# A change to a kernel

A Trainium2 kernel in Tile. Each change is traced through the code before it is run; then its result is given, and at the end why.

## The inputs

From the reference program:

~~~python
D_MODEL = 1024
BATCH = 1
SEQ = 1024
DEPTH = 1
PLE_DIM = 256
HEAD_DIM = 64
DIFF_HEADS = 4
DIFF_QK = 2 * HEAD_DIM
DIFF_V = 2 * HEAD_DIM
DIFF_WIDTH = DIFF_HEADS * DIFF_V
DIL_HEADS = 8
DIL_WIDTH = DIL_HEADS * HEAD_DIM
DIL_PATTERNS = ((128, 1), (512, 4), (2048, 16))
MIX_WIDTH = DIFF_WIDTH + DIL_WIDTH
Q_BLOCK = 128
NORM_EPS = 1e-6
MASK_VALUE = -1e30
IN_SPLIT_SIZES = (
    DIFF_HEADS * DIFF_QK,
    DIFF_HEADS * DIFF_QK,
    DIFF_WIDTH,
    DIL_WIDTH,
    DIL_WIDTH,
    DIL_WIDTH,
    MIX_WIDTH,
)
IN_WIDTH = sum(IN_SPLIT_SIZES)
IN_SPLIT_IDX = tuple(int(v) for v in np.cumsum(IN_SPLIT_SIZES)[:-1])
kernel_name = "hymba_diff_dilated_alibi_ple_encoder"
_drawn_inputs = setup_inputs
def setup_inputs(seed: int = 0) -> dict:
    key = jax.random.key(seed)
    ks = jax.random.split(key, 20)
    f32 = jnp.float32
    def gain(k, n):
        return 1.0 + 0.02 * jax.random.normal(k, (DEPTH, n), f32)
    return {
        "x": jax.random.normal(ks[0], (BATCH, SEQ, D_MODEL), f32),
        "p": jax.random.normal(ks[1], (DEPTH, BATCH, SEQ, PLE_DIM), f32),
        "mix_norm_g": gain(ks[2], D_MODEL),
        "w_in": jax.random.normal(ks[3], (DEPTH, D_MODEL, IN_WIDTH), f32) * D_MODEL ** -0.5,
        "diff_q_norm_g": gain(ks[4], HEAD_DIM),
        "diff_k_norm_g": gain(ks[5], HEAD_DIM),
        "lambda_q1": 0.1 * jax.random.normal(ks[6], (DEPTH, HEAD_DIM), f32),
        "lambda_k1": 0.1 * jax.random.normal(ks[7], (DEPTH, HEAD_DIM), f32),
        "lambda_q2": 0.1 * jax.random.normal(ks[8], (DEPTH, HEAD_DIM), f32),
        "lambda_k2": 0.1 * jax.random.normal(ks[9], (DEPTH, HEAD_DIM), f32),
        "diff_sub_norm_g": gain(ks[10], DIFF_V),
        "dil_q_norm_g": gain(ks[11], HEAD_DIM),
        "dil_k_norm_g": gain(ks[12], HEAD_DIM),
        "w_out": jax.random.normal(ks[13], (DEPTH, MIX_WIDTH, D_MODEL), f32) * MIX_WIDTH ** -0.5,
        "ple_norm_g": gain(ks[14], D_MODEL),
        "w_ple_gate": jax.random.normal(ks[15], (DEPTH, D_MODEL, D_MODEL), f32) * D_MODEL ** -0.5,
        "w_ple_proj": jax.random.normal(ks[16], (DEPTH, PLE_DIM, D_MODEL), f32) * PLE_DIM ** -0.5,
    }
def setup_inputs(seed=0):
    import zlib
    import numpy as np
    out = dict(_drawn_inputs(seed))
    spreads = {}
    factors = {'mix_norm_g': 4.633,
     'diff_q_norm_g': 8.0,
     'diff_k_norm_g': 8.0,
     'lambda_q1': 7.445,
     'lambda_k2': 8.0,
     'diff_sub_norm_g': 24.464,
     'dil_q_norm_g': 8.0,
     'dil_k_norm_g': 8.0,
     'ple_norm_g': 200.0,
     'p': 3.675,
     'w_ple_gate': 5.254,
     'w_ple_proj': 3.681}
    for name, (base, spread) in spreads.items():
        noise = np.random.default_rng([zlib.crc32(name.encode()), seed]).standard_normal(out[name].shape)
        drawn = base * np.exp(spread * noise) if base else spread * noise
        out[name] = __import__('jax').numpy.asarray(drawn.astype(out[name].dtype))
    for name, factor in factors.items():
        out[name] = (out[name] * factor).astype(out[name].dtype)
    return out
~~~

## The kernel

This version passes the check below. Parts that the changes do not touch are left out, as marked.

~~~python
from contextlib import ExitStack
import concourse.bass as bass
import concourse.tile as tile
from concourse import mybir
from concourse.masks import make_identity
from concourse._compat import with_exitstack
F32 = mybir.dt.float32
F32R = mybir.dt.float32r
F16 = mybir.dt.float16
I32 = mybir.dt.int32
AF = mybir.ActivationFunctionType
ALU = mybir.AluOpType
AX = mybir.AxisListType
PSUM = bass.MemoryType.PSUM
DRAM = bass.MemoryType.DRAM
P = 128
S = 1024
D = 1024
NT = 8
EPS = 1e-6
LAM_INIT = 0.2
BIG = 3.0e38
LD_EARLY = 3000
ZW_EARLY = 500
ZP = (5, 5)
Z_PRO = 64
ZP_LATE = 300
Z_ORDER = (0, 1, 4, 5, 6, 7, 2, 3)
WARM = 12
R_PRI = 200
F_PRI = 200
K_PRI = 200
MU = "GVVGGVGV"
MAN3 = 'PAGDS'
MAN2 = "PG"
ENG = {"P": mybir.EngineType.PE, "D": mybir.EngineType.DVE, "A": mybir.EngineType.Activation, "G": mybir.EngineType.Pool, "S": mybir.EngineType.SP}
W2_ENG = "VGVG"
MU2 = "GGGV"
OUT_AT = 2
SUM_AT = 12
SPLIT_AT = 6
TURN_WAIT = 5
FOLD_AT = 1
CL_AT = {(1, 3): (0, 1), (0, 0): (2,)}
LAG = 2
AHEAD = 2
FS = (1, 4, 3)
FILL0 = 55
BITS = 2
Y_IN = {22: (0, 0), 23: (0, 1), 24: (1, 0), 25: (1, 1), 29: (2, 0), 30: (2, 1)}
ZW_AT = 13
Y_AT = (5, 9, 21)
Y_FIRST = (11, 15, 21)
JOIN_AT = 20
GATE_AT = 8
GATE_Y = 5
ZS_AT = 3
YS_AT = 3
SPLIT_Y = 3
ZT = ((6, 8), (4, 8), (6, 8), (6, 10), (6, 40))
C_G1, C_G2, C_BQ, C_BK, C_DQ, C_DK, C_SUB = 0, 8, 16, 17, 18, 19, 20
NVEC = 21
@with_exitstack
def tile_hybrid_layer(ctx: ExitStack, tc, xT, w_att, w_z, w_o, w_g, w_p, pT, vec, lamv, tdil, tdiff, outT):
    nc = tc.nc
    V, A, G, T = nc.vector, nc.scalar, nc.gpsimd, nc.tensor
    cst = ctx.enter_context(tc.tile_pool(name="cst", bufs=1, reuse_waits="tile"))
    drm = ctx.enter_context(tc.tile_pool(name="drm", bufs=1, space=DRAM))
    small = ctx.enter_context(tc.tile_pool(name="small", bufs=2, reuse_waits="tile"))
    ident = cst.tile([P, P], F32, name="ident")
    make_identity(nc, ident)
    ones = cst.tile([P, 1], F32, name="ones")
    V.memset(ones, 1.0)
    warm = cst.tile([P, 1], F32, name="warm")
    A.activation(warm, ones, AF.Exp)
    vec_sb = cst.tile([P, NVEC], F32, name="vec_sb")
    nc.sync.dma_start(vec_sb, vec)
    qgain = cst.tile([P, 2], F32, name="qgain")
    V.tensor_scalar_mul(qgain[:, 0:1], vec_sb[:, C_BQ : C_BQ + 1], -0.125)
    V.tensor_scalar_mul(qgain[:, 1:2], vec_sb[:, C_DQ : C_DQ + 1], -0.125)
    neglam = cst.tile([P, 1], F32, name="neglam")
    rstd = cst.tile([P, NT], F32, name="rstd")
    r2 = cst.tile([P, NT], F32, name="r2")
    def newton_start(y, a):
        V.tensor_scalar(out=y.bitcast(I32), in0=a.bitcast(I32), scalar1=1, scalar2=None, op0=ALU.arith_shift_right)
        yield
        V.tensor_scalar(out=y.bitcast(I32), in0=y.bitcast(I32), scalar1=-1.0, scalar2=float(0x5F3759DF), op0=ALU.mult, op1=ALU.add)
        yield
    def newton_steps(y, a, tmp, steps=3):
        yield from newton_start(y, a)
        for _ in range(steps):
            V.tensor_tensor(out=tmp, in0=y, in1=y, op=ALU.mult)
            yield
            V.scalar_tensor_tensor(out=tmp, in0=tmp, scalar=-0.5, in1=a, op0=ALU.mult, op1=ALU.mult)
            yield
            V.scalar_tensor_tensor(out=y, in0=tmp, scalar=1.5, in1=y, op0=ALU.add, op1=ALU.mult)
            yield
    def newton(y, a, tmp):
        for _ in newton_steps(y, a, tmp):
            pass
    qk_d = {n: drm.tile([4, P, 2, S], F32, name=f"{n}_d") for n in ("bq", "bk", "dq", "dk")}
    bv_d = drm.tile([S, 8, 128], F32, name="bv_d")
    dv_d = drm.tile([S, 4, 256], F32, name="dv_d")
    zs_d = drm.tile([3, P, S], F32, name="zs_d")
    rs_d = drm.tile([NT, P], F32, name="rs_d")
    st_d = drm.tile([4, 8, S], F32, name="st_d")
    f_d = drm.tile([2, 8, S], F32, name="f_d")
    split_last = {}
    def split(hi, lo, src, engine=None):
        A.copy(hi, src)
        engine = engine or V
        split_last[engine is G] = engine.tensor_sub(lo, src, hi.bitcast(F32)).ins
    def pool(name, bufs=1, **kw):
        return tc.tile_pool(name=name, bufs=bufs, reuse_waits="tile", **kw)
    for side, n in (("left", 40), ("right", 120)):
        pad = ctx.enter_context(pool(f"pad_{side}", side=side)).tile([P, n], F32, name=f"pad_{side}")
        G.memset(pad[:, 0:1], 0.0)
    stats = cst.tile([P, 4, 64], F32, name="stats")
    hpool = ctx.enter_context(pool("hpool"))
    def h_tile(name):
        return hpool.tile([P, S], F32R, tag="h", bufs=16, name=name)
    h_hi, h_lo = {}, {}
    for d in range(8):
        h_hi[d], h_lo[d] = h_tile(f"h_hi_{d}"), h_tile(f"h_lo_{d}")
    def load_parts(q, k, nq, nk, ft, rows):
        for a in range(2):
            half = slice(64 * a, 64 * a + 64)
            nc.sync.dma_start(q[half].bitcast(F32), qk_d[nq][ft, rows, a, :])
            nc.sync.dma_start(k[half].bitcast(F32), qk_d[nk][ft, rows, :, :])
    def qk_scale(n):
        return {"bq": qgain[:, 0:1], "dq": qgain[:, 1:2], "bk": vec_sb[:, C_BK : C_BK + 1], "dk": vec_sb[:, C_DK : C_DK + 1]}[n]
    def qk_factor(n, ss, g, tiles=range(NT)):
        ts_, m = slice(tiles[0], tiles[-1] + 1), len(tiles)
        name = f"{n}_{tiles[0]}"
        fac = small.tile([P, NT, g], F32, tag="fac", name=f"fac_{name}")
        tmp = small.tile([P, NT, g], F32, tag="factmp", name=f"factmp_{name}")
        ssn = small.tile([P, NT, g], F32, tag="facs", name=f"facs_{name}")
        V.tensor_mul(ssn[:, ts_], ss[:, ts_], r2[:, ts_, None].broadcast_to([P, m, g]))
        V.tensor_scalar(out=ssn[:, ts_], in0=ssn[:, ts_], scalar1=1.0 / 64, scalar2=EPS, op0=ALU.mult, op1=ALU.add)
        newton(fac[:, ts_], ssn[:, ts_], tmp[:, ts_])
        V.tensor_mul(fac[:, ts_], fac[:, ts_], rstd[:, ts_, None].broadcast_to([P, m, g]))
        return fac
    with ExitStack() as pa:
        wpr = pa.enter_context(pool("wpr"))
        wp = pa.enter_context(pool("wp"))
        rw = pa.enter_context(pool("rw"))
        px = ExitStack()
        xp = px.enter_context(pool("xp"))
        ps_mm = [pa.enter_context(pool(f"ps_mm{n}", n, space=PSUM)) for n in (2, 4)]
        ps_t = pa.enter_context(pool("ps_t1", 2, space=PSUM))
        acc = xp.tile([P, S], F32, name="acc")
        CH = ["bq", "bk"]
        COL = [0, 512, 1024]
        def eng1(k):
            return G if k == "G" else V
        def w_raw(c, b):
            return wpr.tile([P, 2, 512], F32, tag="wraw", bufs=4, name=f"wr_{c}_{b}")
        def w_split(src, name):
            wh = wp.tile([P, 512], F32R, tag="whi", bufs=13, name=f"wh_{name}")
            wl = wp.tile([P, 512], F32R, tag="wlo", bufs=13, name=f"wl_{name}")
            split(wh, wl, src)
            return wh, wl
        def x_tile(name):
            return xp.tile([P, 512], F32, tag="x", bufs=7, name=name)
        def cut_tile(name):
            return up.tile([P, 512], F32R, tag="cut", bufs=5, name=name)
        def finish_v(t, ps):
            for half in range(2):
                vt = cut_tile(f"bv_{t}_{half}").rearrange("p (h a w) -> p h a w", a=2, w=64)
                v = ps[:, half * 256 : half * 256 + 256].rearrange("p (h w) -> p h w", w=64)
                A.activation(vt[:, :, 0, :], v, AF.Copy, scale=rstd[:, t : t + 1])
                V.scalar_tensor_tensor(out=vt[:, :, 1, :], in0=v, scalar=rstd[:, t : t + 1], in1=vt[:, :, 0, :].bitcast(F32), op0=ALU.mult, op1=ALU.subtract)
                nc.sync.dma_start(bv_d[t * P : (t + 1) * P, half * 4 : half * 4 + 4].rearrange("t h w -> t (h w)"), vt.rearrange("p h a w -> p (h a w)").bitcast(F32))
        def qk_sums(c, t, raw, ss):
            sq = up.tile([P, 512], F32, tag="sq", bufs=2, name=f"sq_{c}_{t}")
            A.activation(sq, raw, AF.Square)
            V.reduce_sum(ss[:, t, :], sq.rearrange("p (g w) -> p g w", g=8), axis=AX.X)
        def qk_finish(c, raws, ss, tiles):
# ... lines 179 to 181 left out
            for i, t in enumerate(tiles):
# ... lines 183 to 185 left out
                tp = ps_t.tile([P, 4, P], F32, tag="t", name=f"tp_{n}_{t}")
# ... lines 187 to 194 left out
        pw = ps_t.tile([P, 4, P], F32, tag="t", name="warm_up")
        for n in range(WARM):
            T.matmul(pw[:, 0, :], ident, ident, start=True, stop=True)
        def mm(ps, t, d, w):
            ts_ = slice(t * P, (t + 1) * P)
            wh, wl = w
            T.matmul(ps, h_hi[d][:, ts_], wh, start=(d == 0), stop=False)
            T.matmul(ps, h_hi[d][:, ts_], wl, start=False, stop=False)
            T.matmul(ps, h_lo[d][:, ts_], wh, start=False, stop=(d == 7))
        ps0 = [ps_mm[t > 1].tile([P, 512], F32, tag="mm", name=f"mm_0_{t}") for t in range(6)]
        ps0 += [ps_t.tile([P, 512], F32, tag="t", name=f"mm_0_{t}") for t in (6, 7)]
        wr0 = {}
        for d in range(8):
# ... lines 208 to 211 left out
            for half in range(2):
# ... lines 213 to 223 left out
                else:
                    sqx = xp.tile([P, 512], F32, tag="sq", bufs=2, name=f"sqx_{d}_{half}")
# ... lines 226 to 229 left out
        lam_all = xp.tile([P, 512], F32, tag="s1", bufs=1, name="lam_all")
# ... lines 231 to 234 left out
        lsum = small.tile([P, 2], F32, name="lsum")
# ... lines 236 to 241 left out
        with tc.high_priority(offset=R_PRI):
            pst = ps_t.tile([P, 4, P], F32, tag="t", name="tp_ms")
# ... lines 244 to 246 left out
            ms = small.tile([P, NT], F32, name="ms")
            mst = small.tile([P, NT], F32, name="mst")
# ... lines 249 to 253 left out
        def rows(c, t, ps, ss):
            raw = rw.tile([P, 512], F32, tag="raw", bufs=14, name=f"raw_{c}_{t}")
            A.copy(raw, ps)
            qk_sums(c, t, raw, ss)
            return raw
        ss = small.tile([P, NT, 8], F32, tag="ss", name="ss_0")
        raws = {t: rows(0, t, ps0[t], ss) for t in range(NT)}
        def load_chunk(c):
            wr = [w_raw(c, b) for b in range(4)]
            for b in range(4):
                nc.sync.dma_start(wr[b], w_att[2 * b * P : (2 * b + 2) * P, COL[c] : COL[c] + 512].rearrange("(a p) n -> p a n", p=P))
            return wr
        def chunk(c, wr, done):
            ws = [w_split(wr[d // 2][:, d % 2, :], f"{c}_{d}") for d in range(8)]
            for t in range(NT):
                ps = ps_mm[t % 3 > 0].tile([P, 512], F32, tag="mm", name=f"mm_{c}_{t}")
                for d in range(8):
                    mm(ps, t, d, ws[d])
                done(t, ps)
# ... lines 273 to 276 left out
        ss1 = small.tile([P, NT, 8], F32, tag="ss", name="ss_1")
        raws1 = {}
        def done_k(t, ps):
            raws1[t] = rows(1, t, ps, ss1)
            if t % 4 == 3:
                with tc.high_priority(offset=K_PRI):
                    qk_finish(1, raws1, ss1, (0, 1, 2, 3) if t == 3 else (4, 5, 6, 7))
        chunk(1, wr1, done_k)
        pst2 = ps_t.tile([P, 4, P], F32, tag="t", name="tp_rs")
        T.transpose(pst2[0:NT, 0, :], rstd, ident)
        rrow = small.tile([P, P], F32, tag="row", name="rrow")[0:NT, :]
# ... lines 288 to 290 left out
    o_d = drm.tile([2, 4, P, S], F32, name="o_d")
    with ExitStack() as pb:
# ... lines 293 to 308 left out
        waiting = []
        chain = []
        turns, turns_done = [], []
        def turn_part():
            if turns and next(turns[0], "end") == "end":
                turns.pop(0)
                turn_part()
        def bit(n=1):
            for _ in range(n):
                if chain and next(chain[0], "end") == "end":
                    chain.pop(0)
        def proj():
            wr, ws = {}, {}
            def load_w(c, d):
                wr[c, d] = wpr.tile([P, 512], F32, tag="wraw", bufs=4, name=f"w2r_{c}_{d}")
                nc.sync.dma_start(wr[c, d], w_att[d * P : (d + 1) * P, 1536 + c * 512 : 2048 + c * 512])
            def split_w(c, d):
                wh = wph.tile([P, 512], F32R, tag="whi", bufs=8, name=f"w2h_{c}_{d}")
                wl = wpl.tile([P, 512], F32R, tag="wlo", bufs=8, name=f"w2l_{c}_{d}")
                split(wh, wl, wr.pop((c, d)), G if c and W2_ENG[d % 4] == "G" else V)
                ws[c, d] = wh, wl
                n = 8 * c + d + 4
                if n < 24:
                    load_w(*divmod(n, 8))
            def v_out(t, ps):
                for a in range(2):
                    vt = aq.tile([P, 2, 2, P], F32R, tag="qkhi" if a else "qklo", bufs=2, name=f"v2_{t}_{a}")
                    v = ps[:, a * 256 : a * 256 + 256].rearrange("p (h w) -> p h w", w=P)
                    A.activation(vt[:, :, 0, :], v, AF.Copy, scale=rstd[:, t : t + 1])
                    V.scalar_tensor_tensor(out=vt[:, :, 1, :], in0=v, scalar=rstd[:, t : t + 1], in1=vt[:, :, 0, :].bitcast(F32), op0=ALU.mult, op1=ALU.subtract)
                    nc.sync.dma_start(dv_d[t * P : (t + 1) * P, 2 * a : 2 * a + 2].rearrange("t h w -> t (h w)"), vt.rearrange("p h a w -> p (h a w)").bitcast(F32))
            def rows_out(c, t, ps, ss, raws):
                g = 2 * c + t // 4
                assert 4 * g + t % 4 < 6 or divmod(4 * g + t % 4 - 6, 4) in turns_done
                raw = ap_.tile([P, 512], F32, tag="raw", bufs=6, name=f"raw2_{c}_{t}")
                A.copy(raw, ps)
                sq = ap_.tile([P, 512], F32, tag="sq", bufs=1, name=f"sq2_{c}_{t}")
                G.tensor_mul(sq, raw, raw)
                raws.append((raw, sq))
            def rows_sum(t, ss, raws):
                V.reduce_sum(ss[:, t % 4, :], raws[t % 4][1].rearrange("p (g w) -> p g w", g=8), axis=AX.X)
            def scale(g, ss, raws):
                n, ts_ = ("dq", "dk")[g // 2], slice(4 * (g % 2), 4 * (g % 2) + 4)
                fac, ssn, tmp = (small.tile([P, 4, 8], F32, tag=k, name=f"{k}_{n}{g}") for k in ("fac", "facs", "factmp"))
# ... lines 353 to 377 left out
            def cut(g, p_, fh, tp):
                n, t0 = ("dq", "dk")[g // 2], 512 * (g % 2) + 256 * p_
                gain = qk_scale(n)
                tv = tp.rearrange("p f a w -> p f (a w)")
                hi, lo = (aq.tile([P, 2, 256], F32R, tag=f"qk{k}", bufs=2, name=f"{k}2_{g}_{p_}_{fh}") for k in ("hi", "lo"))
                A.activation(hi, tv, AF.Copy, scale=gain)
                V.scalar_tensor_tensor(out=lo, in0=tv, scalar=gain, in1=hi.bitcast(F32), op0=ALU.mult, op1=ALU.subtract)
                for s_, tl in enumerate((hi, lo)):
                    nc.sync.dma_start(qk_d[n][2 * fh : 2 * fh + 2, :, s_, t0 : t0 + 256].rearrange("f p t -> p f t"), tl.bitcast(F32))
            def turned(g, raws):
                for _ in range(TURN_WAIT):
                    yield
                for p_ in range(2):
                    for fh in range(2):
                        tp = ps_t.tile([P, 2, 2, P], F32, tag="t", name=f"tp2_{g}_{p_}_{fh}")
# ... lines 393 to 405 left out
            for c in range(3):
                for t in range(8):
                    if c < 2 and t % 4 == 0:
                        ss, raws = small.tile([P, 4, 8], F32, tag="ss", name=f"ss2_{c}_{t}"), []
                    ps = ps_m.tile([P, 512], F32, tag="m", name=f"mm2_{c}_{t}")
# ... lines 411 to 431 left out
        def filler(n):
            for _ in range(n):
                next(fill, None)
                for w in list(waiting):
                    w[0] -= 1
                    if w[0] == 0:
                        waiting.remove(w)
                        w[1]()
        kn = np_.tile([P, 2, S + 128], F32R, name="kn")
        vn = np_.tile([P, 9, P], F32R, name="vn")
# ... lines 442 to 446 left out
        def load_qk(h):
            if h > 7:
                return
            ft, rows = h // 2, slice(64 * (h % 2), 64 * (h % 2) + 64)
            qn[h] = np_.tile([P, S], F32R, tag="qn", name=f"qn_{h}")
            load_parts(qn[h], kn[:, :, 64 : 64 + S], "bq", "bk", ft, rows)
            tb[h, 0] = tbp.tile([P, 768], F32, tag="tb1", bufs=1, name=f"tb1_{h}")
            nc.sync.dma_start(tb[h, 0], tdil[h][:, 0:768])
        def load_v(h):
            if h > 7:
                return
            nc.sync.dma_start(vn[64:128, 0, :].bitcast(F32), bv_d[0:64, h, :])
            nc.sync.dma_start(vn[:, 1:8, :].bitcast(F32), bv_d[64 : 64 + 7 * P, h, :].rearrange("(j p) w -> p j w", p=P))
            nc.sync.dma_start(vn[0:64, 8, :].bitcast(F32), bv_d[S - 64 : S, h, :])
            vc[h] = bpa.tile([P, 4, 2, P], F32R, tag="vc", bufs=2, name=f"vc_{h}")
            for r in range(4):
                nc.sync.dma_start(vc[h][:, r].bitcast(F32), bv_d[:, h, :].rearrange("(a p r) w -> r p a w", a=2, r=4)[r])
        def load_t(h):
            if h > 7:
                return
            tb[h, 1] = tbq.tile([P, 384], F32, tag="tb2", bufs=1, name=f"tb2_{h}")
            nc.sync.dma_start(tb[h, 1], tdil[h][:, 768:1152])
        def classes(h, part):
            if part == 0:
                qc[h] = cq.tile([P, 4, 256], F32R, tag="qc", name=f"qc_{h}")
                kc[h] = cq.tile([P, 2, 4, 256], F32R, tag="kc", name=f"kc_{h}")
                G.tensor_copy(qc[h], qn[h].bitcast(F32).rearrange("p (j r) -> p r j", r=4))
            else:
                src = kn[:, part - 1, 64 : 64 + S].bitcast(F32).rearrange("p (j r) -> p r j", r=4)
                (V if h == 0 or part == 1 else G).tensor_copy(kc[h][:, part - 1], src)
# ... lines 477 to 479 left out
        def scores(i):
# ... lines 481 to 483 left out
            ps = ps_s.tile([P, 2, 256], F32, tag="s", name=f"s{kind}_{h}_{u}")
            sp = bpa.tile([P, 2, 256], F32, tag="sp", bufs=4, name=f"e{kind}_{h}_{u}")
# ... lines 486 to 492 left out
        def column(i, a):
            h, kind, u = units[i]
            return 16 * u + 2 * h + a if kind else 8 * h + 2 * u + a
        def table(i, a):
            h, kind, u = units[i]
            o = 128 - a * P if kind else 256 if (u, a) == (0, 0) else 512 if (u, a) == (3, 1) else 0
            return tb[h, kind][:, o : o + 256]
        def least(i):
            if i >= last or units[i][1:] == (0, 4):
                return
            kind = units[i][1]
            sp, ps = es[i]
            for a in range(2):
                col = column(i, a)
                V.tensor_tensor_reduce(out=sp[:, a, :], in0=ps[:, a, :], in1=table(i, a), scale=1.0, scalar=BIG, op0=ALU.add, op1=ALU.min, accum_out=stats[:, 2 * kind, col : col + 1])
        def exps(i):
            if i >= last or units[i][1:] == (0, 4):
                return
            kind = units[i][1]
            sp, _ = es[i]
            for a in range(2):
                col = column(i, a)
                A.activation(sp[:, a, :], sp[:, a, :], AF.Exp, bias=stats[:, 2 * kind, col : col + 1], scale=-1.0, accum_out=stats[:, 2 * kind + 1, col : col + 1])
        def turn(i):
            h, kind, u = units[i]
            pt = ps_t.tile([P, 4, P], F32, tag="t", name=f"t{kind}_{h}_{u}")
            ph = bpb.tile([P, 4, P], F32R, tag="ph", bufs=3, name=f"ph{kind}_{h}_{u}")
            pl = bp.tile([P, 4, P], F32R, tag="pl", bufs=3, name=f"pl{kind}_{h}_{u}")
# ... lines 521 to 539 left out
        def turn_lo(i):
            pt, ph, pl, nb = pts.pop(i)
            V.tensor_sub(pl[:, nb, :], pt[:, nb, :], ph[:, nb, :].bitcast(F32))
            pvs[i] = ph, pl
        def fold(i, po, cols, dsts):
            h, kind, u = units[i]
            own = slice(64 * (h % 2), 64 * (h % 2) + 64)
            other = slice(64 - 64 * (h % 2), 128 - 64 * (h % 2))
            tmp = bp.tile([P, 512], F32, tag="fold", bufs=2, name=f"f{kind}_{h}_{u}")
            A.copy(tmp[own, cols], po[other, cols])
            for dst, cs in dsts:
                V.tensor_add(dst[own], po[own, cs], tmp[own, cs])
        def values(i):
# ... lines 553 to 556 left out
            if u == 0:
                oo[h, kind] = bpb.tile([P, S], F32, tag="os", bufs=2, name=f"oo{kind}_{h}")
            out = oo[h, kind]
            ph, pl = pvs.pop(i)
            if kind:
                if u % 2 == 0:
                    pos[0] = ps_o.tile([P, 512], F32, tag="o", name=f"o2_{h}_{u}")
# ... lines 564 to 572 left out
            else:
                for a in range(2 if u < 4 else 1):
                    j = 2 * u + a
                    if j % 3 == 0:
                        pos[0] = ps_o.tile([P, 512], F32, tag="o", name=f"o1_{h}_{j}")
# ... lines 578 to 586 left out
        def fold1(i, j, po, out, own):
            h = units[i][0]
            if j == 2:
                fold(i, po, slice(128, 512), [(out[:, 0:384], slice(128, 512))])
                return
            if j == 5:
                extras[h] = bp.tile([P, 2, P], F32, tag="extra", bufs=1, name=f"extra_{h}")
            m, w = (0, 384) if j == 5 else (1, 256)
            fold(i, po, slice(0, 128 + w), [(out[:, 384 * (m + 1) : 384 * (m + 1) + w], slice(128, 128 + w)), (extras[h][:, m, :], slice(0, 128))])
            cs = slice(384 * (m + 1) - 128, 384 * (m + 1))
            G.tensor_add(out[own, cs], out[own, cs], extras[h][own, m, :])
# ... lines 598 to 601 left out
                values(i - LAG)
                filler(FS[2])
                return
            h, kind, u = units[i]
            scores(i + AHEAD)
            filler(FS[0])
            least(i + AHEAD)
            bit(2)
            turn(i)
            if (kind, u) in CL_AT and 0 < h + kind < 8:
                for part in CL_AT[kind, u]:
                    classes(h + kind, part)
            exps(i + AHEAD)
            filler(FS[1])
            turn_lo(i)
            bit(2)
            turn_part()
            values(i - LAG)
            turn_part()
            bit(2)
            filler(FS[2] - i % 2)
            if (kind, u) == (0, 1):
                load_qk(h + 1)
            if kind and u == LAG - 1:
                load_v(h + 1)
            if (kind, u) == (1, 3 - AHEAD + 1):
                load_t(h + 1)
        filler(1)
        load_qk(0)
        load_v(0)
        load_t(0)
        filler(FILL0 - 1)
        with tc.manual_schedule(engines={ENG[e] for e in MAN2}):
            for part in range(3):
                classes(0, part)
            for i in range(AHEAD):
                scores(i)
                least(i)
                exps(i)
            for i in range(last + LAG + FOLD_AT + 1):
                step(i)
            filler(10000)
            bit(100)
            while turns:
                turn_part()
    a_d = drm.tile([3, P, S], F32, name="a_d")
    yd_d = drm.tile([6, 2, P, 2, 512], F32, name="yd_d")
    ah = ctx.enter_context(pool("ah", side="right"))
    ps_z = ctx.enter_context(pool("ps_z", 2, space=PSUM))
    ps_t = ctx.enter_context(pool("ps_t3", 2, space=PSUM))
    ps_s = [ctx.enter_context(pool("ps_s3", 2, space=PSUM)), ctx.enter_context(pool("ps_s4", 1, space=PSUM))]
    ps_o = ctx.enter_context(pool("ps_o3", 1, space=PSUM))
    y = [{}, {}]
    held, wo = {}, {}
    with ExitStack() as pb:
        zr = pb.enter_context(pool("zr"))
        zw = [pb.enter_context(pool("zw0")), pb.enter_context(pool("zw1"))]
        vp = pb.enter_context(pool("vp"))
        zq = pb.enter_context(pool("zq"))
        vdp = pb.enter_context(pool("vdp"))
        zp = pb.enter_context(pool("zp", 2))
        kp = pb.enter_context(pool("kp", side="right"))
        lp = pb.enter_context(pool("lp", side="right"))
        kp2 = pb.enter_context(pool("kp2", side="right"))
        xp = pb.enter_context(pool("edp", side="right"))
        bp = pb.enter_context(pool("cp", side="right"))
        td = lp.tile([P, 2048], F16, tag="td", bufs=1, name="td")[:, 0:1920]
        with tc.high_priority(offset=LD_EARLY):
            nc.sync.dma_start(td, tdiff)
        qs, ks, vd = {}, {}, {}
        def load_q(hd, i):
            qs[hd, i] = t = lp.tile([P, 2, 256], F32R, tag="qs", bufs=4, name=f"qs_{hd}_{i}")
            for a in range(2):
                nc.sync.dma_start(t[64 * a : 64 * a + 64].bitcast(F32), qk_d["dq"][hd, :, a, i * 256 : i * 256 + 256].rearrange("(c p) t -> p c t", c=2))
        def load_khi(hd, a):
            if a == 0:
                ks[hd, "hi"] = (vp if hd % 2 else kp).tile([P, 2, S], F32R, tag=f"kh{hd % 2}", name=f"kh_{hd}")
            nc.sync.dma_start(ks[hd, "hi"][64 * a : 64 * a + 64].bitcast(F32), qk_d["dk"][hd, :, 0, :].rearrange("(c p) t -> p c t", c=2))
        def load_klo(hd, c):
            ks[hd, c] = t = (kp2 if hd % 2 else kp).tile([P, S], F32R, tag="kl", bufs=2, name=f"kl_{hd}_{c}")
            for a in range(2):
                nc.sync.dma_start(t[64 * a : 64 * a + 64].bitcast(F32), qk_d["dk"][hd, 64 * c : 64 * c + 64, 1, :])
        def load_vd(hd, b):
            vd[hd, b] = t = vdp.tile([P, 4, 2, P], F32R, tag="vd", bufs=3, name=f"vd_{hd}_{b}")
            nc.sync.dma_start(t.rearrange("p j a w -> p j (a w)").bitcast(F32), dv_d[b * 512 : (b + 1) * 512, hd, :].rearrange("(j p) w -> p j w", p=P))
        with tc.high_priority(offset=LD_EARLY):
            load_q(0, 0)
            load_khi(0, 0)
            load_khi(0, 1)
            load_klo(0, 0)
            load_klo(0, 1)
            load_q(0, 1)
            load_vd(0, 0)
            load_vd(0, 1)
            load_q(0, 2)
        ring = [0]
        def s_tile(shape, name):
            ring[0] += 1
            return ps_s[ring[0] % 3 == 0 or len(ring) > 1].tile(shape, F32, tag="s", name=name)
        rb = zq.tile([P, S], F32, tag="rb", bufs=1, name="rb")
        def f_row(k, h, half):
            if k == 0:
                return f_d[0, h : h + 1, half * 512 : half * 512 + 512].broadcast_to([64, 512])
            return f_d[1].rearrange("h t -> (h t)").rearrange("(o r g j) -> o g r j", o=1, r=4, g=8)[:, h, :, half * P : half * P + P].broadcast_to([64, 4, P])
        def y_load(i, half):
            o = []
            for k in range(2):
                ot = zp.tile([P, 512], F32, tag="od", bufs=6, name=f"od{k}_{i}_{half}")
                fb = zp.tile([P, 512], F32, tag="fb", bufs=2, name=f"fb{k}_{i}_{half}")
                if k == 0:
                    nc.sync.dma_start(ot, o_d[k, i][:, half * 512 : half * 512 + 512])
                else:
                    nc.sync.dma_start(ot.rearrange("p (r j) -> p r j", r=4), o_d[k, i].rearrange("p (r j) -> p r j", r=4)[:, :, half * P : half * P + P])
                for m in range(2):
                    dst = fb[64 * m : 64 * m + 64, :]
                    nc.sync.dma_start(dst if k == 0 else dst.rearrange("p (r j) -> p r j", r=4), f_row(k, 2 * i + m, half))
                o.append((ot, fb))
            return o
        def y_out(i, half, y, other):
            hi, lo = other.bitcast(F32R), y.bitcast(F32R)
            A.copy(hi, y)
            V.tensor_sub(lo, y, hi.bitcast(F32))
            for s_, t in enumerate((other, y)):
                pending.append([YS_AT, lambda s_=s_, t=t: nc.sync.dma_start(yd_d[i, half][:, s_, :], t)])
        def y_tile(i, half):
            t = h_tile(f"y_{i}_{half}").rearrange("p (a t) -> p a t", a=2)
            y[half][i] = t[:, 0, :], t[:, 1, :]
            return t
        def y_in(i, half):
            nc.sync.dma_start(y_tile(i, half).bitcast(F32), yd_d[i, half])
        def y_join(o):
            ov = o[0][0].rearrange("p (j r) -> p r j", r=4)
            return [lambda t=t: G.tensor_mul(t[0], t[0], t[1]) for t in o] + [lambda: G.tensor_add(ov, ov, o[1][0].rearrange("p (r j) -> p r j", r=4))]
        pending = []
        last_z = {}
        def zpath():
            raws, ws = {}, {}
            def load_w(m):
                n, half = divmod(m, 2)
                if n < 10:
                    raws[m] = zr.tile([P, 4, P], F32, tag="zraw", bufs=3, name=f"zraw_{m}")
                    nc.sync.dma_start(raws[m], (w_z[Z_ORDER[n]] if n < 8 else w_o[n - 8])[:, 4 * half : 4 * half + 4])
            def split_hi(m):
                if m in raws:
                    ws[m] = [zw[m % 3 > 0].tile([P, 4, P], F32R, tag="zw", bufs=4 if m % 3 else 2, name=f"z{k}_{m}") for k in ("hi", "lo")]
                    A.copy(ws[m][0], raws[m])
            def split_lo(m):
                if m in raws:
                    hi, lo = ws[m]
                    G.tensor_sub(lo, raws.pop(m), hi.bitcast(F32))
                    pending.append([6, lambda: load_w(m + 3)])
            def gate(f, h, ps, o):
                hs = slice(h * 512, h * 512 + 512)
                zt = zq.tile([P, 512], F32, tag="zt", bufs=2, name=f"zt_{f}_{h}")
                A.activation(zt, ps, AF.Tanh, scale=0.5)
                V.scalar_tensor_tensor(out=zt, in0=zt, scalar=1.0, in1=ps, op0=ALU.add, op1=ALU.mult)
                if f == 3:
                    last_z[h] = zt
                elif f < 4:
                    pending.append([ZS_AT, lambda: nc.sync.dma_start(zs_d[f, :, hs], zt)])
                else:
                    pending.append([GATE_Y, lambda: gate_y(f, h, zt, o)])
            def gate_y(f, h, zt, o):
                G.tensor_mul(o[0][0], o[0][0], zt)
                pending.append([SPLIT_Y, lambda: y_out(f - 4, h, o[0][0], o[1][0])])
            jobs = [(f - 4, h) for f in Z_ORDER if f >= 4 for h in range(2)]
            joins = {}
            def join_in():
                if jobs:
                    i, h = jobs.pop(0)
                    joins[i, h] = y_load(i, h)
            with tc.high_priority(offset=LD_EARLY):
                for m in range(3):
                    load_w(m)
            for m in range(2):
                with tc.high_priority(offset=0 if m else ZW_EARLY):
                    split_hi(m)
                    split_lo(m)
            yield
            def weights_at(m, at):
                pending.append([at, lambda: split_hi(m)])
                pending.append([at + 4, lambda: split_lo(m)])
            def z_products(n, h, ps, ds):
                hs = slice(h * 512, h * 512 + 512)
                for d in ds:
                    hi, lo = (w[:, d % 4, :] for w in ws[2 * n + d // 4])
                    T.matmul(ps, hi, h_hi[d][:, hs], start=(d == 0), stop=False)
                    yield
                    T.matmul(ps, hi, h_lo[d][:, hs], start=False, stop=False)
                    yield
                    T.matmul(ps, lo, h_hi[d][:, hs], start=False, stop=(d == 7))
                    if d < ds[-1]:
                        yield
            def z_done(n, f, h, ps, o):
                V.tensor_mul(ps, ps, rb[:, h * 512 : h * 512 + 512])
                pending.append([GATE_AT if n < 7 else 3, lambda: gate(f, h, ps, o)])
            for n, f in enumerate(Z_ORDER[:7]):
                for h in range(2):
                    weights_at(2 * n + 2 + h, ZW_AT)
                    ps = ps_z.tile([P, 512], F32, tag="z", name=f"psz_{f}_{h}")
                    o = None
                    if f >= 4:
                        for _ in merge:
                            pass
                        if (f - 4, h) not in joins:
                            join_in()
                            at = Y_FIRST
                        else:
                            at = Y_AT
                        o = joins.pop((f - 4, h))
                        for a_, piece in zip(at, y_join(o)):
                            pending.append([a_, piece])
                        pending.append([JOIN_AT, join_in])
                    yield from z_products(n, h, ps, range(8))
                    z_done(n, f, h, ps, o)
                    yield
            n, f = 7, Z_ORDER[7]
            ps = [ps_z.tile([P, 512], F32, tag="z", name=f"psz_{f}_{h}") for h in range(2)]
# ... lines 820 to 830 left out
            for f in range(2):
                for half in range(2):
                    held[f, half] = (ps_s[0] if f else ps_z).tile([P, 512], F32, tag="s" if f else "z", name=f"pso_{f}_{half}")
# ... lines 834 to 846 left out
        def out_products(f, half, d):
            hi, lo = (w[:, d % 4, :] for w in wo[f][d // 4])
            xh, xl = y[half][d]
            ps = held[f, half]
            T.matmul(ps, hi, xh, start=(d == 0), stop=False)
            yield
            T.matmul(ps, hi, xl, start=False, stop=False)
            yield
            T.matmul(ps, lo, xh, start=False, stop=(d == 7))
            yield
        TAGS = ("ss", "fac", "facs", "factmp")
        def merge_dil():
            sv = stats.rearrange("p a c -> p (a c)")
            for a in range(2):
                pt = s_tile([P, P], name=f"pstat_{a}")
                T.transpose(pt, sv[:, a * P : (a + 1) * P], ident)
                row = small.tile([P, P], F32, tag="row", name=f"srow_{a}")
# ... lines 864 to 866 left out
            for k in range(4):
                n[k] = small.tile([P, 64], F32, tag=TAGS[k], name=f"mrg{k}")
# ... lines 869 to 873 left out
            def nat(t):
                return t.rearrange("p (j r) -> p r j", r=4)
            def cls(t):
                return t.rearrange("p (r j) -> p r j", r=4)
            nm1, l1, nm2, l2 = nat(n[0]), nat(n[1]), cls(n[2]), cls(n[3])
            w = [small.tile([P, 4, 16], F32, tag=TAGS[i], name=f"mw{i}") for i in range(4)]
# ... lines 880 to 895 left out
            f1 = small.tile([P, 64], F32, bufs=1, name="f1")
            f2 = small.tile([P, 64], F32, bufs=1, name="f2")
# ... lines 898 to 905 left out
        def z_part(n):
            for _ in range(n):
                next(zgen, None)
                for p in list(pending):
                    p[0] -= 1
                    if p[0] == 0:
                        pending.remove(p)
                        p[1]()
        def head(hd):
            if hd not in heads:
                heads[hd] = [small.tile([P, 8], F32, tag=f"d{n}", name=f"{n}_{hd}") for n in ("l0", "ssq", "sub")]
            return heads[hd]
        def scores(g, c):
# ... lines 919 to 923 left out
            sp = xp.tile([P, S], F32, tag="ed", bufs=5, name=f"ed_{hd}_{i}_{c}")
            nm = small.tile([P, 2], F32, tag=f"nm{c}", name=f"nm_{hd}_{i}_{c}")
# ... lines 926 to 933 left out
        def exps(g, c):
            if not 0 <= g < 32:
                return
            hd, i = divmod(g, 8)
            sp, nm = es[g, c]
            l = heads[hd][0][:, i : i + 1] if c == 0 else small.tile([P, 1], F32, tag="dl1", name=f"l1_{hd}_{i}")
            A.activation(sp, sp, AF.Exp, bias=nm[:, 1:2], scale=-1.0, accum_out=l)
            es[g, c] = sp, l
        def combine(g):
            if not 0 <= g < 32:
                return
            (w, l0), (e1, l1) = es[g, 0], es[g, 1]
            cc = small.tile([P, 1], F32, tag="dc", name=f"dc_{g}")
            V.reciprocal(cc, l1)
            V.tensor_scalar(out=cc, in0=cc, scalar1=neglam, scalar2=l0, op0=ALU.mult, op1=ALU.mult)
            A.activation(e1, e1, AF.Copy, scale=cc)
            for hs in (slice(0, 512), slice(512, 1024)):
                G.tensor_add(w[:, hs], w[:, hs], e1[:, hs])
        def turn(g, b):
            if not 0 <= g < 32:
                return
            k, qo = g // 2, slice((g % 2) * P, (g % 2) * P + P)
            if g % 2 == 0:
                ph[k, b] = bp.tile([P, 4, 256], F32R, tag="phd", bufs=3, name=f"phd_{k}_{b}")
                pl[k, b] = bp.tile([P, 4, 256], F32R, tag="pld", bufs=3, name=f"pld_{k}_{b}")
            pt = ps_t.tile([P, 4, P], F32, tag="t", name=f"td_{g}_{b}")
            for j in range(4):
                T.transpose(pt[:, j, :], es[g, 0][0][:, (4 * b + j) * P : (4 * b + j + 1) * P], ident)
            A.copy(ph[k, b][:, :, qo], pt)
            pts[b] = pt
        pts = {}
        def turn_lo(g, b):
            if not 0 <= g < 32:
                return
            k, qo = g // 2, slice((g % 2) * P, (g % 2) * P + P)
            V.tensor_sub(pl[k, b][:, :, qo], pts[b], ph[k, b][:, :, qo].bitcast(F32))
        pos = {}
        def values(k, b):
            if not 0 <= k < 16:
                return
            hd, i = divmod(2 * k, 8)
            v = vd[hd, b]
            if b == 0:
                pos[k] = ps_o.tile([P, 256], F32, tag="o", name=f"od_{k}")
            po = pos[k]
            for j in range(4):
                T.matmul(po, v[:, j, 0, :], ph[k, b][:, j, :], start=(b == 0 and j == 0), stop=False)
                T.matmul(po, v[:, j, 0, :], pl[k, b][:, j, :], start=False, stop=False)
                T.matmul(po, v[:, j, 1, :], ph[k, b][:, j, :], start=False, stop=(b == 1 and j == 3))
            if b == 1:
                if i == 0:
                    heads["a"] = ah.tile([P, S], F32, tag="asb", name=f"asb_{hd}")
                sq = bp.tile([P, 256], F32, tag="sqd", bufs=1, name=f"sqd_{k}")
                asb = heads["a"]
                def after():
                    A.activation(sq, po, AF.Square)
                    if hd == 3 and i >= 4:
                        V.tensor_mul(asb[:, i * P : (i + 2) * P], po, last_z[1][:, (i - 4) * P : (i - 2) * P])
                    else:
                        A.copy(asb[:, i * P : (i + 2) * P], po)
                    if i == 6 and hd < 3:
                        pending.append([3, lambda: nc.sync.dma_start(a_d[hd], asb)])
                slot.append(after)
                pos[k] = sq
        def sums(k):
            if not 0 <= k < 16:
                return
            hd, i = divmod(2 * k, 8)
            ssq = heads[hd][1]
            pss = ps_o.tile([P, 2], F32, tag="o", name=f"pss_{k}")
            for a in range(2):
                T.matmul(pss[:, a : a + 1], pos[k][:, a * P : (a + 1) * P], ones, start=True, stop=True)
            V.tensor_copy(ssq[:, i : i + 2], pss)
        facs = {}
        def factors(hd, t0=0, t1=8, E=G):
            l0, ssq, sub = (t[:, t0:t1] for t in heads[hd])
            E.tensor_mul(l0, l0, l0)
            yield
            E.tensor_scalar_mul(l0, l0, 128 * EPS)
            yield
            E.tensor_add(sub, ssq, l0)
            yield
            E.tensor_scalar_mul(sub, sub, 1.0 / 128)
            fac = small.tile([P, 8], F32, tag="dfac", name=f"dfac_{hd}_{t0}")[:, t0:t1]
            tmp = small.tile([P, 8], F32, tag="dtmp", name=f"dtmp_{hd}_{t0}")[:, t0:t1]
            if E is V:
                yield from newton_steps(fac, sub, tmp)
            else:
                for _ in newton_start(fac, sub):
                    pass
                for n in range(3):
                    G.tensor_mul(tmp, fac, fac)
                    yield
                    G.tensor_mul(tmp, tmp, sub)
                    yield
                    G.tensor_scalar(out=tmp, in0=tmp, scalar1=-0.5, scalar2=1.5, op0=ALU.mult, op1=ALU.add)
                    yield
                    G.tensor_mul(fac, fac, tmp)
                    yield
            E.tensor_scalar_mul(fac, fac, 0.5 * (1.0 - LAM_INIT))
            for t in range(t0, t1):
                facs[hd, t] = fac[:, t - t0 : t - t0 + 1]
        def spread_fac(hd, half):
            pt = s_tile([P, 512], name=f"pfac_{hd}_{half}")
            for t in range(4):
                T.transpose(pt[:, t * P : (t + 1) * P], facs[hd, 4 * half + t].broadcast_to([P, P]), ident)
            return pt
        ga = {}
        def y_diff_in(hd, half):
            hs = slice(half * 512, half * 512 + 512)
            at = zp.tile([P, 512], F32, tag="od", bufs=6, name=f"ya_{hd}_{half}")
            zs = zp.tile([P, 512], F32, tag="fb", bufs=2, name=f"yz_{hd}_{half}")
            nc.sync.dma_start(at, a_d[hd, :, hs])
            nc.sync.dma_start(zs, zs_d[hd, :, hs])
            ga[hd, half] = at, zs
        def y_diff(hd, half):
            at, zs = ga[hd, half]
            V.scalar_tensor_tensor(out=at, in0=spread_fac(hd, half), scalar=vec_sb[:, C_SUB : C_SUB + 1], in1=at, op0=ALU.mult, op1=ALU.mult)
            G.tensor_mul(at, at, zs)
            if hd < 2:
                pending.append([SPLIT_Y, lambda: y_out(4 + hd, half, at, zs)])
        def y_split(i, half, src):
            y_tile(i, half)
            hi, lo = y[half][i]
            A.copy(hi, src)
            V.tensor_sub(lo, src, hi.bitcast(F32))
        def y_last(half):
            hs = slice(half * 512, half * 512 + 512)
            t = heads["a"][:, hs]
            V.scalar_tensor_tensor(out=t, in0=spread_fac(3, half), scalar=vec_sb[:, C_SUB : C_SUB + 1], in1=t, op0=ALU.mult, op1=ALU.mult)
            y_split(7, half, t)
        small_ops = []
        def bit(n=1):
            for _ in range(n):
                if small_ops and next(small_ops[0], "end") == "end":
                    small_ops.pop(0)
        slot = []
        def fetch(g):
            hd, i = divmod(g, 8)
            if i % 2 == 0:
                n = 4 * hd + i // 2 + 3
                if n < 16:
                    load_q(*divmod(n, 4))
            if hd < 3:
                if i in (1, 2):
                    load_khi(hd + 1, i - 1)
                elif i in (3, 4):
                    load_klo(hd + 1, i - 3)
                elif i == 5:
                    load_vd(hd + 1, 0)
            if hd and i == 2:
                load_vd(hd, 1)
        def step(g):
            k = g // 2
            zp_ = ZP[0], ZP[1] + (g % 3 == 0)
            if g >= 31:
                zp_ = ZT[g - 31]
            for f in slot:
                f()
            slot.clear()
            scores(g + 1, 0)
            bit(BITS)
            z_part(zp_[0])
            exps(g + 1, 0)
            combine(g)
            bit(BITS)
            turn(g - 1, 0)
            turn(g - 1, 1)
            if g % 2:
                sums(k - 2)
                if g in (11, 19, 27):
                    small_ops.append(factors((g - 11) // 8))
                elif g == 31:
                    small_ops.append(factors(3, 0, 4, V))
                elif g == 35:
                    for _ in factors(3, 4, 8, V):
                        pass
            scores(g + 1, 1)
            turn_lo(g - 1, 0)
            turn_lo(g - 1, 1)
            bit(BITS)
            if g % 2:
                values(k - 1, 0)
            else:
                values(k - 2, 1)
            bit(BITS)
            if g < 32:
                fetch(g)
            z_part(zp_[1])
            if g in Y_IN:
                y_diff_in(*Y_IN[g])
            if g - 1 in Y_IN:
                y_diff(*Y_IN[g - 1])
            if g in (32, 33):
                y_split(6, g - 32, ga[2, g - 32][0])
            if g == 33:
                bit(100)
                G.tensor_mul(heads["a"][:, 0:512], heads["a"][:, 0:512], last_z[0])
            if g == 34:
                y_last(0)
            bit(BITS)
            exps(g + 1, 1)
        next(zgen)
        nc.sync.dma_start(rb, rs_d.rearrange("(o a) b -> o (a b)", o=1).broadcast_to([P, S]))
        next(merge)
        small_ops.append(merge)
        with tc.high_priority(offset=-ZP_LATE):
            z_part(Z_PRO)
        with tc.manual_schedule(engines={ENG[e] for e in MAN3}):
            scores(0, 0)
            exps(0, 0)
            scores(0, 1)
            exps(0, 1)
            for g in range(36):
                step(g)
            z_part(1000)
    x1_d = drm.tile([8, P, S], F32, name="x1_d")
    r2_d = drm.tile([NT, P], F32, name="r2_d")
    with ExitStack() as pc:
        hp = [None, pc.enter_context(pool("hp1"))]
# ... lines 1154 to 1161 left out
        def c_tile(name):
            cycle[0] += 1
            i = cycle[0] % 6
            return (ps_s[1], ps_o, ps_z, ps_z, ps_s[0], ps_s[0])[i - 1].tile([P, 512], F32, tag="sozzss"[i - 1], name=name)
        def p_tile(shape, name):
            return ps_t.tile(shape, F32, tag="t", name=name)
        def stage(name, src, q=nc.sync):
            t = inp.tile([P, 512], F32, tag="in", bufs=8, name=name)
            q.dma_start(t, src)
            return t
        def raw_in(src, f, nm):
            raw = wq.tile([P, 8, P], F32, tag="raw", bufs=2, name=f"wr_{nm}_{f}")
            nc.sync.dma_start(raw, src[f])
            return raw
        def fixed(src, f, nm, raw=None, engine=None):
            raw = raw or raw_in(src, f, nm)
            hi = wq.tile([P, 8, P], F32R, tag="hi", bufs=2, name=f"wh_{nm}_{f}")
            lo = wq.tile([P, 8, P], F32R, tag="lo", bufs=2, name=f"wl_{nm}_{f}")
            split(hi, lo, raw, engine)
            return hi, lo
        def pair(p, tag, bufs, name):
            t = p.tile([P, 2, 512], F32R, tag=tag, bufs=bufs, name=f"{tag}_{name}")
            return t[:, 0, :], t[:, 1, :]
        def product(ps, w, x, ds, first, last):
            hi, lo = w
            for d in ds:
                xh, xl = x[d]
                T.matmul(ps, hi[:, d, :], xh, start=(d == first), stop=False)
                T.matmul(ps, hi[:, d, :], xl, start=False, stop=False)
                T.matmul(ps, lo[:, d, :], xh, start=False, stop=(d == last))
        h = [{}, {}]
        acc = st.tile([P, S], F32, name="acc2")
        xins = {}
        def x_in(f, half):
            xins[f, half] = stage(f"xin_{f}_{half}", xT[f * P : (f + 1) * P, half * 512 : half * 512 + 512])
        def out_x1(f, half, ps):
# ... lines 1198 to 1200 left out
            x1 = x1p.tile([P, 512], F32, tag="x1", bufs=4, name=f"x1_{f}_{half}")
# ... lines 1202 to 1209 left out
            else:
                sq = sqp.tile([P, 512], F32, tag="sq2", bufs=2, name=f"sq2_{f}_{half}")
# ... lines 1212 to 1234 left out
        def norm2():
# ... lines 1236 to 1238 left out
            ms = small.tile([P, NT], F32, name="ms2")
            mst = small.tile([P, NT], F32, name="mst2")
            rs2 = small.tile([P, NT], F32, name="rs2")
# ... lines 1242 to 1245 left out
            row = small.tile([P, P], F32, tag="row", name="rrow2")[0:NT, :]
            V.tensor_copy(row, pt)
            nc.sync.dma_start(r2_d, row)
            rb2 = ah.tile([P, S], F32, tag="asb", name="rb2")
# ... lines 1250 to 1252 left out
        for half in range(2):
# ... lines 1254 to 1259 left out
        def out_gate(f, half, ps, pl):
            x1 = stage(f"x1b_{f}_{half}", x1_d[f, :, half * 512 : half * 512 + 512], A)
            gt = x1p.tile([P, 512], F32, tag="x1", bufs=4, name=f"gt_{f}_{half}")
            last = (f, half) == (7, 1)
            for c in range(2 if last else 1):
                cs = slice(c * 256, c * 256 + 256) if last else slice(0, 512)
                hs = slice(half * 512 + cs.start, half * 512 + cs.stop)
                V.tensor_mul(gt[:, cs], ps[:, cs], rb2[:, hs])
                A.activation(gt[:, cs], gt[:, cs], AF.Tanh, scale=0.5)
                V.scalar_tensor_tensor(out=gt[:, cs], in0=gt[:, cs], scalar=1.0, in1=pl[:, cs], op0=ALU.add, op1=ALU.mult)
                V.tensor_add(gt[:, cs], gt[:, cs], x1[:, cs])
                (A if c else nc.sync).dma_start(outT[f * P : (f + 1) * P, hs], gt[:, cs])
        rb2 = None
        for f in range(8):
            w = fixed(w_g, f, "g")
            if f % 4 == 0:
                wpr = ep.tile([P, 4, 2, P], F32, tag="wpr", bufs=1, name=f"wpr_{f}")
                A.dma_start(wpr, w_p[f // 4])
                wph, wpl = (ep.tile([P, 4, 2, P], F32R, tag=f"wp{k}", bufs=1, name=f"wp{k}_{f}") for k in ("hi", "lo"))
# ... lines 1279 to 1309 left out
    def blocks(w):
        k, n = w.shape
        return np.ascontiguousarray(w.reshape(k // P, P, n // P, P).transpose(2, 1, 0, 3))
    def by_four(w):
        k, n = w.shape
        t = w.reshape(k // P, P, n // 512, 4, P).transpose(2, 1, 3, 0, 4)
        return np.ascontiguousarray(t)
    def col(v):
        return v.reshape(-1, P).T
# ... lines 1319 to 1337 left out
def kernel(**inputs):
# ... lines 1339 to 1345 left out
    for name, a in _arrange(inputs).items():
        a = _np.ascontiguousarray(a)
        arrays[f"in_{name}_dram"] = a
        args.append(nc.dram_tensor(f"in_{name}_dram", a.shape, _mybir.dt.from_np(a.dtype), kind="ExternalInput").ap())
    args.append(nc.dram_tensor("out_0_dram", (D, S), _mybir.dt.float32, kind="ExternalOutput").ap())
# ... lines 1351 to 1355 left out
~~~

## The check

Each version is built for the chip and then run in the instruction-level simulator with its race detector on. The run must end, and the outputs must be finite and agree with the reference within bounds. A version can fail by a data race, a semaphore race, a deadlock, NaN or inf, wrong values, a read of memory that it has not written, or a refusal by the build. The simulator fills memory that was never written with NaN and refuses most reads of bytes that still belong to an earlier tile. Tile gives a tile its slot at its first write; tiles of one tag take their slots in the order in which the code first writes them, while other ready work may be reordered; a deadlock over slots is found when the kernel is built.

## Change 1, to the kernel above

~~~diff
--- before.py
+++ after.py
@@ -55,8 +55,8 @@
 GATE_AT = 8
 GATE_Y = 5
 ZS_AT = 3
-YS_AT = 3
-SPLIT_Y = 3
+YS_AT = 6
+SPLIT_Y = 9
 ZT = ((6, 8), (4, 8), (6, 8), (6, 10), (6, 40))
 C_G1, C_G2, C_BQ, C_BK, C_DQ, C_DK, C_SUB = 0, 8, 16, 17, 18, 19, 20
 NVEC = 21
@@ -707,7 +707,7 @@
             o = []
             for k in range(2):
                 ot = zp.tile([P, 512], F32, tag="od", bufs=6, name=f"od{k}_{i}_{half}")
-                fb = zp.tile([P, 512], F32, tag="fb", bufs=2, name=f"fb{k}_{i}_{half}")
+                fb = zp.tile([P, 512], F32, tag="fb", bufs=3, name=f"fb{k}_{i}_{half}")
                 if k == 0:
                     nc.sync.dma_start(ot, o_d[k, i][:, half * 512 : half * 512 + 512])
                 else:
@@ -1042,7 +1042,7 @@
         def y_diff_in(hd, half):
             hs = slice(half * 512, half * 512 + 512)
             at = zp.tile([P, 512], F32, tag="od", bufs=6, name=f"ya_{hd}_{half}")
-            zs = zp.tile([P, 512], F32, tag="fb", bufs=2, name=f"yz_{hd}_{half}")
+            zs = zp.tile([P, 512], F32, tag="fb", bufs=3, name=f"yz_{hd}_{half}")
             nc.sync.dma_start(at, a_d[hd, :, hs])
             nc.sync.dma_start(zs, zs_d[hd, :, hs])
             ga[hd, half] = at, zs
~~~

### Trace

1. Hunk 1: `YS_AT` goes 3→6 and `SPLIT_Y` 3→9. These are countdowns in `pending`, one tick per `z_part` iteration. They move `y_out` (ScalarE copy, VectorE subtract, tags `od`/`fb`) and its two DMAs into `yd_d`. Hunk 2: tag `fb` in `y_load` gets 3 slots. Hunk 3: the same in `y_diff_in`. No PSUM bank, shape or index changes.

2. Job clock. `z_products` yields 23 times, and one more follows `z_done`, so a job takes about 24 ticks. For a gated job starting at s, the `y_join` multiplies run at s+5 and s+9 (`Y_AT`), or s+11 and s+15 for the first. The join for the next job is issued at s+20. The gate runs near s+32 and `gate_y` near s+37. `y_out` moves from s+40 to s+46, and the `yd_d` store from s+43 to s+52.

3. Can `od` run out in the joins? Six slots hold three joins. Job j+3 loads at s+68, and job j's last reader, the store, is now issued at s+52. The manually ordered SP queue therefore meets the release first. The `od` margin is 16 ticks.

4. Does `fb` stay occupied through the longer split? In the join path `y_out` uses `o[0][0]` and `o[1][0]`, both `od`. The `fb` tiles end at the multiplies, before the s+20 load. This closes on `G.tensor_mul(t[0], t[0], t[1])`.

5. The diff path is different: `y_out(4 + hd, half, at, zs)` writes `hi` into `zs`, an `fb` tile, so `fb` lives until the store. Steps give 10 or 11 ticks.
 - g=22: tile A is loaded. g=23: B is loaded, then `y_diff` of A queues `y_out`.
 - g=24: `y_out` of A fires at tick 9 of the step, and C is loaded at its end. With two slots this DMA would need A before A's store was issued; the third slot serves it.
 - g=25: A's store fires at tick 15, that is tick 5 of this step. The fourth tile is loaded at the end of the step and takes A's slot after the store.
 - g=29 and 30: B, C and the fourth tile were stored by about step 28.
No load precedes the store that frees its slot.

6. `od` at the handover from joins to diff. The last joined job starts near tick 96+7·24=264, and step 22 ends near tick 302 (64 prologue plus about 10.3 per step). The first diff `od` needs a slot from job 5 (start 216, store 268); the third, at g=24, needs one from job 6 (240, 292); g=29 needs one from job 7 (264, store 316, about step 24). All are released in time.

7. Is `yd_d` written before `y_in` reads it? The stores now fall at about 316 for (3,1), 327 for (4,0), 338 for (4,1), 348 for (5,0) and 358 for (5,1). The call sites of `y_in` are in left-out zpath lines. What is printed is that `y_tile` takes tag `h` with 16 slots, all held by `h_hi`/`h_lo`, which the final z feature still reads; it starts near tick 336. The tiles for i=5 are the eleventh and twelfth, so about six d must be finished. If the two halves are interleaved by d, that is near tick 372, after 358. The exact calls are not visible; the slot needs point to a margin.

8. Closures and overwrites. `lambda s_=s_, t=t` binds per store; `gate_y` and `y_diff` bind function arguments. New entries are not decremented within the same pass, because it iterates `list(pending)`. `G.tensor_mul(at, at, zs)` precedes the overwrite of `zs`, and Tile tracks both. Late entries drain in `z_part(1000)`. Operands and engines of `y_out` are unaltered.

9. Space, per partition, in the z phase: hpool 65536, zr 6144, zw 12288, vp 8192, zq 8192, vdp 12288, zp 18432 (16384 before), ah 4096, kp 16384, lp 12288, kp2 8192, edp 20480, cp 25600, in all 218112. Printed cst is about 1.8 KiB, small about 4.5 KiB and the pads 640 bytes, giving roughly 225100 against 229376 active bytes. The Trainium skill gives about 208 KiB usable after the descriptor scratch, but the prior version already used about 218 KiB on this count, so that reserve does not bind here in full. Against the active bytes about 4 KiB remains beyond the added 2 KiB, less what the reserve takes; left-out small tiles could take a little.

10. Forecast: a pass. The riskiest new access is the diff-path load into `fb` at g=24 and 25 while `zs` awaits its store; the `bufs=3` line closes it. Smaller doubts are the unseen `y_in` positions and the tight space.

Verdict before the run: it passes the check (chance of passing: 83 in 100).

### Result

The version passed the check.

## Why change 1 passed

A near version deadlocked:

~~~text
DeadlockException: Deadlock detected!
Tile yz_1_0_7040 (needed by I-7042, InstDMACopy from kernel.py::1047) is waiting for a slot of tag 'fb' of pool 'zp' (bufs=2); all of that tag's slots are held by yz_0_0_6861, yz_0_1_6950.
If the tiles on a line above must be live at the same time, raise bufs= for their tag or give some of them another tag.
  line 1351, in kernel: with _tile.TileContext(nc, schedule_with_timeline_sim=True) as tc:
~~~

From that version to this one:

~~~diff
--- before.py
+++ after.py
@@ -708,5 +708,5 @@
             for k in range(2):
                 ot = zp.tile([P, 512], F32, tag="od", bufs=6, name=f"od{k}_{i}_{half}")
-                fb = zp.tile([P, 512], F32, tag="fb", bufs=2, name=f"fb{k}_{i}_{half}")
+                fb = zp.tile([P, 512], F32, tag="fb", bufs=3, name=f"fb{k}_{i}_{half}")
                 if k == 0:
                     nc.sync.dma_start(ot, o_d[k, i][:, half * 512 : half * 512 + 512])
@@ -1043,5 +1043,5 @@
             hs = slice(half * 512, half * 512 + 512)
             at = zp.tile([P, 512], F32, tag="od", bufs=6, name=f"ya_{hd}_{half}")
-            zs = zp.tile([P, 512], F32, tag="fb", bufs=2, name=f"yz_{hd}_{half}")
+            zs = zp.tile([P, 512], F32, tag="fb", bufs=3, name=f"yz_{hd}_{half}")
             nc.sync.dma_start(at, a_d[hd, :, hs])
             nc.sync.dma_start(zs, zs_d[hd, :, hs])
~~~

The riskiest place is the diff path at `y_diff_in`. There `y_out(4 + hd, half, at, zs)` writes into `zs`, so an `fb` tile stays live until its `yd_d` store.

`y_diff` for (0, 0) runs at the end of step 23 and queues its `y_out`. Step 24 has 11 ticks (5 plus 6, as `g % 3 == 0`). With `SPLIT_Y = 9` and `YS_AT = 6`, `y_out` comes at tick 9 and the store would come at tick 15, which is tick 4 of step 25. But `yz_1_0` is loaded at the end of step 24, when `yz_0_0` and `yz_0_1` are both unstored.

With `bufs=2` that load must wait for a store issued later on the same manually ordered SP queue. The near version's message names exactly this: `yz_1_0` waits on tag `fb`, held by `yz_0_0` and `yz_0_1`.

`bufs=3` gives `yz_1_0` its own slot. `yz_1_1`, loaded at the end of step 25, takes the slot of `yz_0_0`, stored at tick 4. The remaining three are stored by step 28, before the loads of step 29.

In the kernel before the change, 3 plus 3 ticks put the store at tick 6 of step 24, so two slots sufficed. The deciding rule, that a tile waits for a free slot of its tag, comes from the message.

On a chip. No chip run of this version is shown, and a pass in the simulator leaves that open.

The trace in hindsight. Step 5 decided it. It has one false number: "tick 15, that is tick 5 of this step". Step 24 has 11 ticks, so tick 15 is tick 4 of step 25; the conclusion stands, and step 7's 327 (323 plus 4) already agrees with tick 4.

Of the counts in steps 2, 6 and 9, these recompute: 24 ticks per job, tick 302 at the end of step 22, and 218112 bytes. The joined jobs' times from the gate onward are one tick late in steps 2, 3, 6 and 7: `z_done` appends its entry inside `next(zgen)`, so the same iteration of `z_part` already decrements it. The gate comes at s+31 and the store at s+51, so the margin in step 3 is 17 ticks, not 16; the conclusions stand.

Step 7 rests on left-out `y_in` calls and guesses that the halves interleave. Step 9 estimates the small pools and infers that the scratch reserve does not bind fully. The pass settles both doubts for the simulator and the build only.

To carry over. When a countdown delays the last reader of a tile in a manually ordered queue, count the ticks from each load to that reader's issue, and check that the tag has enough slots for every load issued before it.
